# A change to a kernel

A Trainium2 kernel in Tile. Each change is traced through the code before it is run; then its result is given, and at the end why.

## The inputs

From the reference program:

~~~python
D_MODEL = 2048
BATCH = 1
SEQ = 256
DEPTH = 2
HEAD_DIM = 128
N_HEADS = D_MODEL // HEAD_DIM
BRANCH_WIDTH = N_HEADS * HEAD_DIM
DSWA_PATTERNS = ((128, 1), (512, 4), (2048, 16))
N_GROUPS = 3
DSWA_QBLOCK = 128
MOBA_BLOCK = 256
MOBA_TOPK = 3
MOBA_QCHUNK = 16
N_MIXERS = 2
N_A = (DEPTH + 1) // 2
N_B = DEPTH // 2
A_IN_WIDTH = (3 * N_GROUPS + 1) * BRANCH_WIDTH
B_IN_WIDTH = 4 * BRANCH_WIDTH
EPS = 1e-6
NEG = -1e30
kernel_name = "hybrid_dilated_moba_adaln_trunk"
_drawn_inputs = setup_inputs
def setup_inputs(seed: int = 0) -> dict:
    key = jax.random.key(seed)
    ks = jax.random.split(key, 10)
    f32 = jnp.float32
    x = jax.random.normal(ks[0], (BATCH, SEQ, D_MODEL), f32)
    c = jax.random.normal(ks[1], (BATCH, D_MODEL), f32)
    norm_w = 1.0 + 0.02 * jax.random.normal(ks[2], (DEPTH, D_MODEL), f32)
    mod_w = jax.random.normal(ks[3], (DEPTH, D_MODEL, 3 * D_MODEL), f32) * (0.5 * D_MODEL ** -0.5)
    mod_b = 0.02 * jax.random.normal(ks[4], (DEPTH, 3 * D_MODEL), f32)
    a_w_in = jax.random.normal(ks[5], (N_A, D_MODEL, A_IN_WIDTH), f32) * D_MODEL ** -0.5
    a_w_out = jax.random.normal(ks[6], (N_A, BRANCH_WIDTH, D_MODEL), f32) * BRANCH_WIDTH ** -0.5
    b_w_in = jax.random.normal(ks[7], (N_B, D_MODEL, B_IN_WIDTH), f32) * D_MODEL ** -0.5
    b_w_out = jax.random.normal(ks[8], (N_B, BRANCH_WIDTH, D_MODEL), f32) * BRANCH_WIDTH ** -0.5
    final_norm_w = 1.0 + 0.02 * jax.random.normal(ks[9], (D_MODEL,), f32)
    return {"x": x, "c": c, "norm_w": norm_w, "mod_w": mod_w, "mod_b": mod_b,
            "a_w_in": a_w_in, "a_w_out": a_w_out, "b_w_in": b_w_in, "b_w_out": b_w_out,
            "final_norm_w": final_norm_w}
def setup_inputs(seed=0):
    import zlib
    import numpy as np
    out = dict(_drawn_inputs(seed))
    spreads = {}
    factors = {'norm_w': 8.0, 'mod_b': 4.903, 'final_norm_w': 2.791}
    for name, (base, spread) in spreads.items():
        noise = np.random.default_rng([zlib.crc32(name.encode()), seed]).standard_normal(out[name].shape)
        drawn = base * np.exp(spread * noise) if base else spread * noise
        out[name] = __import__('jax').numpy.asarray(drawn.astype(out[name].dtype))
    for name, factor in factors.items():
        out[name] = (out[name] * factor).astype(out[name].dtype)
    return out
~~~

## The kernel

This version passes the check below.

~~~python
import math
from contextlib import ExitStack
import numpy as np
import concourse.bass as bass
import concourse.tile as tile
from concourse import mybir
from concourse.masks import make_identity
from concourse._compat import with_exitstack
F32 = mybir.dt.float32
F32R = mybir.dt.float32r
AF = mybir.ActivationFunctionType
ALU = mybir.AluOpType
AX = mybir.AxisListType
P = 128
S = 256
D = 2048
KC = D // P
H = 16
DH = 128
EPS = 1e-6
SCALE = DH ** -0.5
GC = 512
NB = 4
SLOPES = [2.0 ** (-8.0 * (i + 1) / H) for i in range(H)]
MASKED = -1.0e33
def distance_masks():
    m = np.arange(P)
    def block(tq, tk, rule):
        d = (2 * m[:, None] + tq) - (2 * m[None, :] + tk)
        return np.where(rule(d), -d.astype(np.float32), np.float32(MASKED)).astype(np.float32)
    near = lambda d: (d >= 0) & (d <= 128)
    every = lambda n: (lambda d: (d >= 0) & (d % n == 0))
    causal = lambda d: d >= 0
    cols = [block(0, 0, near), block(0, 1, near), block(0, 0, every(4)), block(0, 0, every(16)),
            block(1, 0, near), block(1, 1, near)]
    cols += [block(tq, tk, causal) for tq in range(2) for tk in range(2)]
    return np.ascontiguousarray(np.concatenate(cols, axis=1))
@with_exitstack
def trunk_kernel(ctx: ExitStack, tc: tile.TileContext, x, c, norm_w, mod_w, mod_b, a_w_in, a_w_out,
                 b_w_in, b_w_out, final_norm_w, dmask, out):
    nc = tc.nc
    pool = lambda name, bufs, **k: ctx.enter_context(tc.tile_pool(name=name, bufs=bufs, **k))
    const = pool("const", 1)
    hpool = pool("hpool", 1)
    ypool = pool("ypool", 1)
    rawp = pool("rawp", 5)
    wp = pool("wp", NB)
    tp = pool("tp", 3)
    ptp = pool("ptp", 2)
    tmpp = pool("tmpp", 1)
    maccp = pool("maccp", 2)
    small = pool("small", 4)
    actp = pool("actp", 1)
    PS = bass.MemoryType.PSUM
    ps_acc = pool("ps_acc", 2, space=PS)
    ps_s = pool("ps_s", 1, space=PS)
    ps_t = pool("ps_t", 1, space=PS)
    ps_o = pool("ps_o", 1, space=PS)
    ps_y = pool("ps_y", 1, space=PS)
    ctx.enter_context(tc.manual_schedule())
    x_v = x[0].rearrange("(m a) d -> m a d", a=2)
    out_v = out[0].rearrange("(m a) d -> m a d", a=2)
    xnT = [ypool.tile([P, 8, S], F32, name=f"xnT{i}", tag=f"y{i}") for i in range(2)]
    xin = [ypool.tile([P, D], F32, name=f"xin{i}", tag=f"y{2 + i}") for i in range(2)]
    rows = tp.tile([P, 512], F32, name="t")
    rows_c, rows_n, rows_b, cs = rows[:KC, 0:P], rows[:2 * KC, P:2 * P], rows[:96, 2 * P:3 * P], rows[:KC, 3 * P:]
    nc.scalar.dma_start(rows_c, c.rearrange("o (k p) -> (o k) p", p=P))
    nc.scalar.dma_start(rows_n, norm_w.rearrange("l (k p) -> (l k) p", p=P))
    nc.scalar.dma_start(rows_b, mod_b.rearrange("l (k p) -> (l k) p", p=P))
    gate = const.tile([P, D], F32, name="gate")
    dm = const.tile([P, 10 * P], F32, name="dm")
    ident = const.tile([P, P], F32, name="ident")
    make_identity(nc, ident)
    ones = const.tile([P, P], F32, name="ones")
    nc.gpsimd.memset(ones, 1.0)
    nhalf = const.tile([P, 2], F32, name="nhalf")
    nc.gpsimd.memset(nhalf, -0.5)
    ccT = const.tile([P, KC], F32, name="ccT")
    nwT = const.tile([P, 2 * KC], F32, name="nwT")
    mbT = const.tile([P, 96], F32, name="mbT")
    abB = const.tile([P, 2 * KC], F32, name="abB")
    ssp = const.tile([P, 8], F32, name="ssp")
    nc.scalar.activation(cs, rows_c, AF.Silu)
    pst = ps_t.tile([P, 512], F32, name="pst", tag="t")
    nc.tensor.transpose(pst[:, 0:KC], cs, ident[:KC, :KC])
    nc.vector.tensor_copy(ccT, pst[:, 0:KC])
    psn = ps_y.tile([P, 512], F32, name="py", tag="yt")
    nc.tensor.transpose(psn[:, 16:48], rows_n, ident[:32, :32])
    nc.tensor.transpose(psn[:, 48:144], rows_b, ident[:96, :96])
    nc.vector.tensor_copy(nwT, psn[:, 16:48])
    nc.vector.tensor_copy(mbT, psn[:, 48:144])
    for l in range(2):
        m1 = mbT[:, 48 * l + 16:48 * l + 32]
        nc.vector.tensor_scalar(m1, m1, 1.0, None, op0=ALU.add)
    slots = {}
    def slot(i, name, dtype=F32):
        if i < 12:
            return actp.tile([P, 1024], dtype, name=name, tag=f"a{i}")
        y = 2 + (i - 12) // 2
        if i % 2 == 0:
            slots[y] = ypool.tile([P, 2048], F32, name=f"ext{y}", tag=f"y{y}")
        return slots[y][:, (i % 2) * 1024:(i % 2 + 1) * 1024]
    def mac(acc, raw, kc, first):
        if first:
            nc.vector.tensor_scalar(acc, raw, ccT[:, kc:kc + 1], None, op0=ALU.mult)
        else:
            nc.vector.scalar_tensor_tensor(acc, raw, ccT[:, kc:kc + 1], acc, op0=ALU.mult, op1=ALU.add)
    STRIPS = [1, 2, 2, 2, 1]
    strip_acc = {}
    start_ps = ps_t.tile([P, 512], F32, name="pst", tag="t")
    start_acc = maccp.tile([P, 1024], F32, name="macc", tag="macc")
    def start_unit(u):
        part, i = 1 - u // 4, u % 4
        raw = rawp.tile([P, 4, 256], F32, name="raw", tag="raw")
        src = mod_w[0, i * 512:(i + 1) * 512, part * D:part * D + 256]
        nc.sync.dma_start(raw, src.rearrange("(c p) n -> p c n", p=P))
        for k in range(4):
            kc = 4 * i + k
            if u < 4 or u > 5:
                mac(start_acc[:, part * 256:(part + 1) * 256], raw[:, k], kc, (u, k) in ((0, 0), (6, 0)))
                continue
            for b in range(2):
                nc.tensor.matmul(start_ps[:, b:b + 1], raw[:, k, b * P:(b + 1) * P], ccT[:, kc:kc + 1],
                                 start=u == 4 and k == 0 and b == 0, stop=False, skip_group_check=True)
    def start_sums():
        for n in (2, 3, 0, 1):
            nc.tensor.matmul(start_ps[:, n:n + 1], start_acc[:, n * P:(n + 1) * P], ones[:, 0:1], start=False,
                             stop=True, skip_group_check=True)
        return start_ps
    def strip_unit(s, u):
        w = 256 * STRIPS[s]
        n = 1024 // w
        part, i = divmod(u, KC // n)
        if u == 0:
            strip_acc[s] = maccp.tile([P, 1024], F32, name="macc", tag="macc")
        raw = rawp.tile([P, n, w], F32, name="raw", tag="raw")
        n0 = part * D + sum(STRIPS[:s]) * 256
        nc.sync.dma_start(raw, mod_w[0, i * n * P:(i + 1) * n * P, n0:n0 + w].rearrange("(c p) n -> p c n", p=P))
        for k in range(n):
            mac(strip_acc[s][:, part * w:(part + 1) * w], raw[:, k], i * n + k, i == 0 and k == 0)
    piece_acc = {}
    def piece_unit(layer, part, half, kc):
        key = (layer, part, half)
        if kc == 0:
            piece_acc[key] = maccp.tile([P, 1024], F32, name="macc", tag="macc")
        raw = rawp.tile([P, 1024], F32, name="raw", tag="raw")
        n0 = part * D + half * 1024
        nc.sync.dma_start(raw, mod_w[layer, kc * P:(kc + 1) * P, n0:n0 + 1024])
        mac(piece_acc[key], raw, kc, kc == 0)
    def column_sums(acc, n):
        pc = ps_t.tile([P, 512], F32, name="pst", tag="t")
        for b in range(n):
            nc.tensor.matmul(pc[:, b:b + 1], acc[:, b * P:(b + 1) * P], ones[:, 0:1], start=True, stop=True)
        return pc
    def gate_end(layer, half, n):
        pg = ps_t.tile([P, 512], F32, name="pst", tag="t")
        nc.tensor.matmul(pg, ones, piece_acc[layer, 2, half][:, n * 512:(n + 1) * 512], start=True, stop=True)
        g = gate[:, half * 1024 + n * 512:half * 1024 + (n + 1) * 512]
        nc.vector.tensor_tensor(g, g, pg, op=ALU.add)
    def piece_end(layer, part, half):
        pc = column_sums(piece_acc[layer, part, half], 8)
        k0 = half * 8
        mb = mbT[:, 48 + part * 16 + k0:48 + part * 16 + k0 + 8]
        dst = abB[:, part * 16 + k0:part * 16 + k0 + 8]
        nc.vector.tensor_tensor(dst, pc[:, 0:8], mb, op=ALU.add)
        if part == 1:
            nc.vector.tensor_tensor(dst, dst, nwT[:, 16 + k0:16 + k0 + 8], op=ALU.mult)
    def add_piece(i0, i1, layer, part, half):
        for kc in range(KC):
            at(i0 + kc * (i1 - i0) // KC, piece_unit, layer, part, half, kc)
        if part == 2:
            at(i1 + 4, gate_end, layer, half, 0)
            at(i1 + 5, gate_end, layer, half, 1)
        else:
            at(i1 + 4, piece_end, layer, part, half)
    def load_gate(layer):
        row = mod_b[layer:layer + 1, 2 * D:3 * D]
        nc.gpsimd.dma_start(gate, row.to_broadcast([P, D]))
    def rstd_of(ss, n):
        r = small.tile([P, 2], F32, name="rstd")
        nc.gpsimd.tensor_scalar(r[:, :n], ss, 1.0 / D, EPS, op0=ALU.mult, op1=ALU.add)
        nc.gpsimd.tensor_tensor(r[:, :n], r[:, :n], nhalf[:, :n], op=ALU.pow)
        return r
    def split(dst, src):
        hi = dst[:, :, 0]
        nc.scalar.activation(hi, src, AF.Copy)
        nc.vector.tensor_tensor(dst[:, :, 1], src, hi.bitcast(F32), op=ALU.subtract)
    start_r = []
    def start_rstd(tt):
        nc.sync.dma_start(xin[tt], x_v[:, tt])
        ss = small.tile([P, 2], F32, name="ss0")
        sq = tmpp.tile([P, 1024], F32, name="sq", tag="tmp")
        for i in range(2):
            nc.scalar.activation(sq, xin[tt][:, i * 1024:(i + 1) * 1024], AF.Square, accum_out=ss[:, i:i + 1])
        st = small.tile([P, 1], F32, name="ss1")
        nc.gpsimd.tensor_tensor(st, ss[:, 0:1], ss[:, 1:2], op=ALU.add)
        start_r.append(rstd_of(st, 1))
    def start_scale(g, tt):
        xc = xin[tt][:, g * 512:(g + 1) * 512]
        nc.scalar.activation(xc, xc, AF.Copy, scale=start_r[tt][:, 0:1])
    def start_transpose(g, tt):
        pt = (ps_s, ps_o)[tt].tile([P, 512], F32, name="pxt", tag="so"[tt])
        for b in range(4):
            k = 4 * g + b
            nc.tensor.transpose(pt[:, b * P:(b + 1) * P], xin[tt][:, k * P:(k + 1) * P], ident)
        nc.scalar.activation(xnT[g // 2][:, 4 * (g % 2):4 * (g % 2) + 4, tt * P:(tt + 1) * P],
                             pt.rearrange("p (k t) -> p k t", k=4), AF.Copy)
    hA = hpool.tile([P, KC, 2, S], F32R, name="hA", tag="h")
    def strip_end(s):
        n = 2 * STRIPS[s]
        k0 = 2 * sum(STRIPS[:s])
        pc = column_sums(strip_acc[s], 2 * n) if s else start_sums()
        ab = small.tile([P, 8], F32, name="ab")
        nc.vector.tensor_tensor(ab[:, 4:4 + n], pc[:, n:2 * n], mbT[:, 16 + k0:16 + k0 + n], op=ALU.add)
        nc.vector.tensor_tensor(ab[:, 4:4 + n], ab[:, 4:4 + n], nwT[:, k0:k0 + n], op=ALU.mult)
        nc.vector.tensor_tensor(ab[:, 0:n], pc[:, 0:n], mbT[:, k0:k0 + n], op=ALU.add)
        hf = tmpp.tile([P, 4, S], F32, name="hf", tag="tmp")
        for b in range(n):
            k = k0 + b
            src = xnT[k // 8][:, k % 8]
            nc.scalar.activation(hA[:, k, 0], src, AF.Identity, scale=ab[:, 4 + b:5 + b], bias=ab[:, b:b + 1])
            nc.vector.tensor_scalar(hf[:, b], src, ab[:, 4 + b:5 + b], ab[:, b:b + 1], op0=ALU.mult, op1=ALU.add)
            nc.vector.tensor_tensor(hA[:, k, 1], hf[:, b], hA[:, k, 0].bitcast(F32), op=ALU.subtract)
    def moving(ps, st, kcs, w, tts, first, last):
        wh, wl = w
        for tt in tts:
            for i, kc in enumerate(kcs):
                o = ps[:, tt * GC:(tt + 1) * GC]
                hi, lo = (st(kc)[:, n, tt * P:(tt + 1) * P] for n in range(2))
                f, l = first and i == 0, last and i == len(kcs) - 1
                nc.tensor.matmul(o, hi, wh[:, i], start=f, stop=False, skip_group_check=True)
                nc.tensor.matmul(o, hi, wl[:, i], start=False, stop=False, skip_group_check=True)
                nc.tensor.matmul(o, lo, wh[:, i], start=False, stop=l, skip_group_check=True)
    def stationary(ps, st, kcs, w, first, last):
        wh, wl = w
        for h in range(4):
            o = ps[:, h * S:(h + 1) * S]
            for i, kc in enumerate(kcs):
                f, l = first and i == 0 and h % 2 == 0, last and i == len(kcs) - 1
                hi, lo = st(kc)[:, 0, :], st(kc)[:, 1, :]
                wc = slice(h * P, (h + 1) * P)
                nc.tensor.matmul(o, wh[:, i, wc], hi, start=f, stop=False, skip_group_check=True)
                nc.tensor.matmul(o, wh[:, i, wc], lo, start=False, stop=False, skip_group_check=True)
                nc.tensor.matmul(o, wl[:, i, wc], hi, start=False, stop=l, skip_group_check=True)
    units, steps, tasks, first_tasks, conv = [], [], {}, {}, {}
    def add_unit(w, u, n0, hold=None, after=-1):
        src = w[u * 256:(u + 1) * 256, n0:n0 + GC].rearrange("(c p) n -> p c n", p=P)
        units.append({"src": src, "hold": hold, "after": after, "first": None, "last": None})
        return len(units) - 1
    def add_step(n, pe):
        i = len(steps)
        steps.append((n, pe))
        if units[n]["first"] is None:
            units[n]["first"] = i
        units[n]["last"] = i
        return i
    def at(i, f, *a):
        tasks.setdefault(i, []).append((f, a))
    def at_once(i, f, *a):
        first_tasks.setdefault(i, []).append((f, a))
    to_finish = []
    def convert(n):
        raw = rawp.tile([P, 2, GC], F32, name="raw", tag="raw")
        nc.sync.dma_start(raw, units[n]["src"])
        if units[n]["hold"] is None:
            wh = wp.tile([P, 2, GC], F32R, name="wh")
            wl = wp.tile([P, 2, GC], F32R, name="wl")
        else:
            wh, wl = (slot(i, "held", F32R).rearrange("p (c n) -> p c n", c=2) for i in units[n]["hold"])
        nc.scalar.activation(wh, raw, AF.Copy)
        to_finish.append((raw, wh, wl))
        conv[n] = (wh, wl)
    def finish_converts():
        for raw, wh, wl in to_finish:
            nc.vector.tensor_tensor(wl, raw, wh.bitcast(F32), op=ALU.subtract)
        to_finish.clear()
    def plan_conversions():
        ring, held, e, plan = [], {}, -1, {}
        for n, u in enumerate(units):
            if u["hold"] is None:
                free = max(u["after"], units[ring[-NB]]["last"] if len(ring) >= NB else -1)
                ring.append(n)
            else:
                free = max(u["after"], held.get(u["hold"][0], -1))
                held[u["hold"][0]] = u["last"]
            e = max(e, free, u["first"] - 8)
            plan.setdefault(e, []).append(n)
        return plan
    groups = {}
    def group_ps(key):
        if key not in groups:
            groups[key] = ps_acc.tile([P, 1024], F32, name="acc", tag="acc")
        return groups[key]
    act = {}
    ys = {}
    def act_of(l, j, p):
        if (l, j, p) not in act:
            act[l, j, p] = slot(slot_of(l, j, p), f"act{l}{j}{p}")
        return act[l, j, p]
    def heads_of(l, j, p):
        return act[l, j, p].rearrange("p (h t) -> p h t", h=4)
    def tokens_of(l, j, p, hh):
        return act[l, j, p].rearrange("p (a n) -> p a n", a=2)[:, :, hh * P:(hh + 1) * P]
    def y_of(l, j):
        if (l, j) not in ys:
            ys[l, j] = ypool.tile([P, 4, 2, S], F32R, name=f"y{l}{j}", tag=f"y{j}")
        return ys[l, j]
    def bias_exp(ps, dmc, slope, n, t, l):
        w = 512 // n
        nc.vector.scalar_tensor_tensor(t, dmc, slope / SCALE, ps, op0=ALU.mult, op1=ALU.add)
        m = small.tile([P, 2], F32, name="m")
        nc.vector.tensor_reduce(m[:, :n], t.rearrange("p (n w) -> p n w", n=n), axis=AX.X, op=ALU.max)
        nm = small.tile([P, 2], F32, name="nm")
        nc.vector.tensor_scalar(nm[:, :n], m[:, :n], -SCALE, None, op0=ALU.mult)
        for i in range(n):
            nc.scalar.activation(t[:, i * w:(i + 1) * w], t[:, i * w:(i + 1) * w], AF.Exp, bias=nm[:, i:i + 1],
                                 scale=SCALE, accum_out=l[:, i:i + 1])
    def transpose_p(t):
        pt = ps_t.tile([P, 512], F32, name="pst", tag="t")
        for b in range(4):
            nc.tensor.transpose(pt[:, b * P:(b + 1) * P], t[:, b * P:(b + 1) * P], ident)
        pT = ptp.tile([P, 4, P], F32, name="pT")
        nc.scalar.activation(pT, pt.rearrange("p (b q) -> p b q", b=4), AF.Copy)
        return pT
    def item_a(j, hh, tt, base, offsets):
        st = {}
        head = 4 * j + hh
        tok = slice(tt * P, (tt + 1) * P)
        blocks = [(0, slice(0, S)), (1, tok), (2, tok)]
        order = blocks if tt == 0 else blocks[1:] + blocks[:1]
        def s0():
            ps = ps_s.tile([P, 512], F32, name="pss", tag="s")
            n = 0
            for g, ks in order:
                w = ks.stop - ks.start
                nc.tensor.matmul(ps[:, n:n + w], heads_of("A", j, f"q{g}")[:, hh, tok],
                                 heads_of("A", j, f"k{g}")[:, hh, ks], start=True, stop=True)
                n += w
            st["t"] = tp.tile([P, 512], F32, name="t")
            st["l"] = small.tile([P, 2], F32, name="l", bufs=8)
            bias_exp(ps, dm[:, 256 * tt:256 * tt + 512], SLOPES[head], 1, st["t"], st["l"])
        def s1():
            st["pT"] = transpose_p(st["t"])
        def s2():
            po = ps_o.tile([P, 512], F32, name="po", tag="o")
            vs = []
            for g, ks in order:
                vs += [tokens_of("A", j, f"v{g}", hh)[:, a] for a in ((0, 1) if g == 0 else (tt,))]
            for n, vv in enumerate(vs):
                nc.tensor.matmul(po[:, 0:P], st["pT"][:, n], vv, start=n == 0, stop=n == 3)
            rl = small.tile([P, 2], F32, name="rl")
            nc.vector.reciprocal(rl[:, 0:1], st["l"][:, 0:1])
            st["y"] = small.tile([P, 2, P], F32, name="ysb", bufs=3)
            nc.vector.scalar_tensor_tensor(st["y"][:, 0], po[:, 0:P], rl[:, 0:1], tokens_of("A", j, "z", hh)[:, tt],
                                           op0=ALU.mult, op1=ALU.mult)
        def s3():
            py = ps_y.tile([P, 512], F32, name="py", tag="yt")
            nc.tensor.transpose(py[:, 0:P], st["y"][:, 0], ident)
            split(y_of("A", j)[:, hh:hh + 1, :, tok], py[:, None, 0:P])
        for n, f in zip(offsets, (s0, s1, s2, s3)):
            at(base + n, f)
    def item_b(j, hh, base, offsets):
        st = {}
        head = 4 * j + hh
        def s0():
            ps = ps_s.tile([P, 512], F32, name="pss", tag="s")
            for tt in range(2):
                nc.tensor.matmul(ps[:, tt * S:(tt + 1) * S], heads_of("B", j, "q")[:, hh, tt * P:(tt + 1) * P],
                                 heads_of("B", j, "k")[:, hh], start=True, stop=True)
            st["t"] = tp.tile([P, 512], F32, name="t")
            st["l"] = small.tile([P, 2], F32, name="l", bufs=8)
            bias_exp(ps, dm[:, 768:1280], SLOPES[head], 2, st["t"], st["l"])
        def s1():
            st["pT"] = transpose_p(st["t"])
        def s2():
            v, z = tokens_of("B", j, "v", hh), tokens_of("B", j, "z", hh)
            po = ps_o.tile([P, 512], F32, name="po", tag="o")
            for tt in range(2):
                for a in range(2):
                    nc.tensor.matmul(po[:, tt * P:(tt + 1) * P], st["pT"][:, 2 * tt + a], v[:, a],
                                     start=a == 0, stop=a == 1)
            rl = small.tile([P, 2], F32, name="rl")
            nc.vector.reciprocal(rl, st["l"])
            st["y"] = small.tile([P, 2, P], F32, name="ysb", bufs=3)
            for tt in range(2):
                nc.vector.scalar_tensor_tensor(st["y"][:, tt], po[:, tt * P:(tt + 1) * P], rl[:, tt:tt + 1],
                                               z[:, tt], op0=ALU.mult, op1=ALU.mult)
        def s3():
            py = ps_y.tile([P, 512], F32, name="py", tag="yt")
            for tt in range(2):
                nc.tensor.transpose(py[:, tt * P:(tt + 1) * P], st["y"][:, tt], ident)
            split(y_of("B", j)[:, hh:hh + 1], py[:, None, 0:S])
        for n, f in zip(offsets, (s0, s1, s2, s3)):
            at(base + n, f)
    PARTS = ["v0", "v1", "v2", "z", "q0", "k0", "q1", "k1", "q2", "k2"]
    PARTS_B = ["v", "z", "q", "k"]
    COL = {"z": 9}
    for g in range(3):
        COL[f"q{g}"], COL[f"k{g}"], COL[f"v{g}"] = 3 * g, 3 * g + 1, 3 * g + 2
    COL_B = {"q": 0, "k": 1, "v": 2, "z": 3}
    SLOTS_A = [list(range(10)), [10, 11, 12, 13, 14, 15, 0, 1, 2, 3],
               [4, 5, 6, 7, 8, 9, 10, 11, 0, 1], [2, 3, 4, 5, 6, 7, 8, 9, 10, 11]]
    XI = [0, 1, 2, 3]
    HOLD = [(4, 5), (6, 7), (8, 9), (10, 11)]
    EARLY = 6
    def slot_of(l, j, p):
        return SLOTS_A[j][PARTS.index(p)] if l == "A" else 4 + (4 * j + PARTS_B.index(p)) % 8
    wA, wB = a_w_in[0], b_w_in[0]
    st_a = lambda kc: hA[:, kc]
    def product(p, key, st, n, u, first, last):
        def pe():
            kcs = (2 * u, 2 * u + 1)
            if p[0] in "qk":
                stationary(group_ps(key), st, kcs, conv[n], first, last)
            else:
                moving(group_ps(key), st, kcs, conv[n], (0, 1), first, last)
        return add_step(n, pe)
    def evac_partial(key, s):
        _, l, j, p = key
        dst, ps = act_of(l, j, p), groups[key]
        if s == 0:
            nc.scalar.activation(dst, ps, AF.Copy)
        else:
            nc.vector.tensor_tensor(dst, dst, ps, op=ALU.add)
    def evac(l, j, p):
        nc.scalar.activation(act_of(l, j, p), groups[l, j, p], AF.Silu if p[0] == "z" else AF.Copy)
    def silu_in_place(l, j, p):
        nc.scalar.activation(act[l, j, p], act[l, j, p], AF.Silu)
    first_parts = [(0, p) for p in PARTS] + [(1, p) for p in PARTS[:EARLY]]
    u0 = 0
    for s, width in enumerate(STRIPS):
        i0 = len(steps)
        for j, p in first_parts:
            for u in range(u0, u0 + width):
                n = add_unit(wA, u, COL[p] * D + j * GC)
                i = product(p, (s, "A", j, p), st_a, n, u, u == u0, u == u0 + width - 1)
            at_once(i, evac_partial, (s, "A", j, p), s)
            if s == len(STRIPS) - 1 and p == "z":
                at(i + 1, silu_in_place, "A", j, p)
        u0 += width
        if s < len(STRIPS) - 1:
            loads = 8 * STRIPS[s + 1]
            for t in range(loads):
                at(i0 + t * (len(steps) - i0 - 5) // loads, strip_unit, s + 1, t)
            at(len(steps) - 3, strip_end, s + 1)
    first_end = len(steps)
    for i in range(6):
        at(2 * i, start_scale, 1 + i // 2, i % 2)
        at(2 * i + 2, start_transpose, 1 + i // 2, i % 2)
    for j in range(1, 4):
        i0 = len(steps)
        for i in range(8):
            base = i0 + i if j == 1 else i0 + 1 + 2 * i
            item_a(j - 1, i // 2, i % 2, base, (0, 2, 4, 6))
        for n, p in enumerate(PARTS[EARLY:] if j == 1 else PARTS):
            for u in range(8):
                m = add_unit(wA, u, COL[p] * D + j * GC)
                i = product(p, ("A", j, p), st_a, m, u, u == 0, u == 7)
            at_once(i + 6 if j == 1 and n == 0 else i, evac, "A", j, p)
    at(first_end - 60, load_gate, 0)
    at(first_end - 50, lambda: nc.gpsimd.dma_start(dm, dmask))
    pieces = [(0, 2, 0), (0, 2, 1), (1, 0, 0), (1, 0, 1), (1, 1, 0), (1, 1, 1)]
    span = (first_end + 16, len(steps) - 8)
    for n, piece in enumerate(pieces):
        add_piece(*(span[0] + (n + k) * (span[1] - span[0]) // len(pieces) for k in range(2)), *piece)
    def out_steps(l, w, epilogue, hold):
        w = w[0]
        st = lambda kc: ys[l, kc // 4][:, kc % 4]
        def step(g, u, n=None, tts=(0, 1)):
            n = add_unit(w, u, g * GC) if n is None else n
            def pe():
                moving(group_ps(("o", l, g)), st, (2 * u, 2 * u + 1), conv[n], tts, u == 0, u == 7)
            return add_step(n, pe)
        b0 = len(steps)
        for g in range(2):
            for u in range(6):
                step(g, u)
        for u in (6, 7):
            for g in range(2):
                i = step(g, u)
                if u == 7:
                    at_once(i, epilogue, g, (0, 1))
        for u in range(8):
            i = step(2, u)
        at_once(i, epilogue, 2, (0, 1))
        both = 0 if hold else 4
        for u in range(both):
            step(3, u)
        ns = {u: add_unit(w, u, 3 * GC, HOLD[u] if hold and u < 4 else None, b0 + 12 if hold else -1) for u in range(both, 8)}
        for u in range(both, 8):
            mid = step(3, u, ns[u], (0,))
        at_once(mid, epilogue, 3, (0,))
        for u in range(both, 8):
            i = step(3, u, ns[u], (1,))
        at_once(i, epilogue, 3, (1,))
        return b0, mid, i
    X = {}
    def load_x(g):
        X[g] = slot(XI[g], f"x{g}").rearrange("p (a n) -> p a n", a=2)
        nc.gpsimd.dma_start(X[g], x_v[:, :, g * GC:(g + 1) * GC])
    def epilogue(l):
        def f(g, tts):
            ps = groups["o", l, g].rearrange("p (a n) -> p a n", a=2)
            tmp = tmpp.tile([P, 2, GC], F32, name="tmp", tag="tmp")
            for tt in tts:
                nc.vector.tensor_tensor(tmp[:, tt], ps[:, tt], gate[:, g * GC:(g + 1) * GC], op=ALU.mult)
            for tt in tts:
                nc.vector.tensor_tensor(X[g][:, tt], X[g][:, tt], tmp[:, tt], op=ALU.add)
                nc.scalar.activation(tmp[:, tt], X[g][:, tt], AF.Square,
                                     accum_out=ssp[:, tt * 4 + g:tt * 4 + g + 1])
        return f
    def total_rstd(tt):
        st = small.tile([P, 1], F32, name="ss1")
        nc.vector.tensor_reduce(st, ssp[:, tt * 4:tt * 4 + 4], axis=AX.X, op=ALU.add)
        return rstd_of(st, 1)
    b0, mid, last = out_steps("A", a_w_out, epilogue("A"), True)
    for i in range(8):
        item_a(3, i // 2, i % 2, b0 + i, (0, 2, 4, 6))
    at(b0 - 10, load_x, 0)
    at(b0 - 10, load_x, 1)
    at(b0 + 12, load_x, 2)
    at(b0 + 12, load_x, 3)
    hB_box = []
    rB, hfB = {}, {}
    def norm_b(tt):
        r = total_rstd(tt)
        rB[tt] = small.tile([P, P], F32, name="diag", bufs=2)
        nc.scalar.activation(rB[tt], ident, AF.Copy, scale=r[:, 0:1])
    def norm_transpose(tt, g):
        if not hB_box:
            hB_box.append(hpool.tile([P, KC, 2, S], F32R, name="hB", tag="h"))
        pt = (ps_s, ps_o)[g % 2].tile([P, 512], F32, name="pxt", tag="so"[g % 2])
        for b in range(4):
            nc.tensor.matmul(pt[:, b * P:(b + 1) * P], X[g][:, tt, b * P:(b + 1) * P], rB[tt], start=True, stop=True)
        hf = tp.tile([P, 4, P], F32, name="t")
        hs = tmpp.tile([P, 2, P], F32, name="hs", tag="tmp")
        n = 3 - g % 2
        for b in range(4):
            k = 4 * g + b
            src, a, s = pt[:, b * P:(b + 1) * P], abB[:, 16 + k:17 + k], abB[:, k:k + 1]
            if b < n:
                nc.vector.tensor_scalar(hf[:, b], src, a, s, op0=ALU.mult, op1=ALU.add)
            else:
                nc.scalar.activation(hs[:, b - n], src, AF.Identity, scale=a, bias=s)
        hfB[tt, g] = (n, hf[:, :n], hs[:, :4 - n])
    def norm_split(tt, g):
        n, hf, hs = hfB[tt, g]
        split(hB_box[0][:, 4 * g:4 * g + n, :, tt * P:(tt + 1) * P], hf)
        split(hB_box[0][:, 4 * g + n:4 * g + 4, :, tt * P:(tt + 1) * P], hs)
    for tt, i in enumerate((mid, last)):
        at_once(i, norm_b, tt)
        for g, n in enumerate((4, 5, 6, 8)):
            at_once(i + n, norm_transpose, tt, g)
            at(i + n, norm_split, tt, g)
    st_b = lambda kc: hB_box[0][:, kc]
    for j in range(4):
        i0 = len(steps)
        if j:
            for i in range(4):
                item_b(j - 1, i, i0 + 1 + 4 * i, (0, 2, 4, 6))
        for p in PARTS_B:
            col = COL_B[p] * D + j * GC
            if j == 0 and p == "v":
                ns = [add_unit(wB, u, col, HOLD[u] if u < 4 else None)
                      for u in range(8)]
                for tt in range(2):
                    for u, n in enumerate(ns):
                        def pe(n=n, u=u, tt=tt, key=("B", j, p)):
                            moving(group_ps(key), st_b, (2 * u, 2 * u + 1), conv[n], (tt,), u == 0, u == 7)
                        i = add_step(n, pe)
            else:
                for u in range(8):
                    i = product(p, ("B", j, p), st_b, add_unit(wB, u, col), u, u == 0, u == 7)
            at_once(i, evac, "B", j, p)
        if j == 0:
            at(i0, load_gate, 1)
        if j in (1, 2):
            add_piece(i0, i0 + 32, 1, 2, j - 1)
    b0, mid, last = out_steps("B", b_w_out, epilogue("B"), False)
    for i in range(4):
        item_b(3, i, b0 + 2 * i, (0, 2, 4, 6))
    fw = []
    def load_fw():
        for i in range(2):
            fw.append(slot(4 + i, f"fw{i}"))
            nc.gpsimd.dma_start(fw[i], final_norm_w[None, i * 1024:(i + 1) * 1024].to_broadcast([P, 1024]))
    at(b0, load_fw)
    def times_fw(g, tt):
        f = fw[g // 2][:, (g % 2) * GC:(g % 2 + 1) * GC]
        nc.vector.tensor_tensor(X[g][:, tt], X[g][:, tt], f, op=ALU.mult)
    def finish(tt):
        r = total_rstd(tt)
        for g in range(4):
            o = X[g][:, tt]
            if g == 3:
                f = fw[1][:, GC:]
                nc.vector.scalar_tensor_tensor(o, o, r[:, 0:1], f, op0=ALU.mult, op1=ALU.mult)
            elif g == 1:
                nc.scalar.activation(o, o, AF.Copy, scale=r[:, 0:1])
            else:
                nc.vector.tensor_scalar(o, o, r[:, 0:1], None, op0=ALU.mult)
            (nc.scalar if g % 2 else nc.sync).dma_start(out_v[:, tt, g * GC:(g + 1) * GC], o)
    for n in range(6):
        at(mid - 5 + n, times_fw, n // 2, n % 2)
    at_once(mid, finish, 0)
    at_once(last, finish, 1)
    plan = plan_conversions()
    for u in range(8):
        start_unit(u)
        if u in (1, 2):
            start_rstd(u - 1)
        if u == 6:
            for tt in range(2):
                start_scale(0, tt)
                start_transpose(0, tt)
    strip_end(0)
    for n in plan.get(-1, []):
        convert(n)
    finish_converts()
    for i, (n, pe) in enumerate(steps):
        pe()
        for f, a in first_tasks.get(i, []):
            f(*a)
        finish_converts()
        for m in plan.get(i, []):
            convert(m)
        for f, a in tasks.get(i, []):
            f(*a)
_INS = ["x", "c", "norm_w", "mod_w", "mod_b", "a_w_in", "a_w_out", "b_w_in", "b_w_out", "final_norm_w"]
_OUTS = [((1, S, D), "float32")]
def kernel(**inputs):
    import numpy as _np
    import concourse.bacc as _bacc
    import concourse.tile as _tile
    from concourse import mybir as _mybir
    from concourse.bass_utils import run_bass_kernel_spmd as _run
    nc = _bacc.Bacc("TRN2", target_bir_lowering=False, num_devices=1)
    arrays, args = {}, []
    given = {name: _np.ascontiguousarray(inputs[name]) for name in _INS}
    given["dmask"] = distance_masks()
    for name, a in given.items():
        arrays[f"in_{name}_dram"] = a
        args.append(nc.dram_tensor(f"in_{name}_dram", a.shape, _mybir.dt.from_np(a.dtype), kind="ExternalInput").ap())
    for i, (shape, dtype) in enumerate(_OUTS):
        dt = _mybir.dt.from_np(_np.dtype(dtype))
        args.append(nc.dram_tensor(f"out_{i}_dram", shape, dt, kind="ExternalOutput").ap())
    with _tile.TileContext(nc) as tc:
        trunk_kernel(tc, *args)
    r = _run(nc, [arrays], core_ids=[0])
    return r.results[0]["out_0_dram"]
~~~

## The check

Each version is built for the chip and then run in the instruction-level simulator with its race detector on. The run must end, and the outputs must be finite and agree with the reference within bounds. A version can fail by a data race, a semaphore race, a deadlock, NaN or inf, wrong values, a read of memory that it has not written, or a refusal by the build. The simulator fills memory that was never written with NaN and refuses most reads of bytes that still belong to an earlier tile. Tile gives a tile its slot at its first write; tiles of one tag take their slots in the order in which the code first writes them, while other ready work may be reordered; a deadlock over slots is found when the kernel is built.

## Change 1, to the kernel above

~~~diff
--- before.py
+++ after.py
@@ -84,14 +84,15 @@
     pst = ps_t.tile([P, 512], F32, name="pst", tag="t")
     nc.tensor.transpose(pst[:, 0:KC], cs, ident[:KC, :KC])
     nc.vector.tensor_copy(ccT, pst[:, 0:KC])
-    psn = ps_y.tile([P, 512], F32, name="py", tag="yt")
-    nc.tensor.transpose(psn[:, 16:48], rows_n, ident[:32, :32])
-    nc.tensor.transpose(psn[:, 48:144], rows_b, ident[:96, :96])
-    nc.vector.tensor_copy(nwT, psn[:, 16:48])
-    nc.vector.tensor_copy(mbT, psn[:, 48:144])
-    for l in range(2):
-        m1 = mbT[:, 48 * l + 16:48 * l + 32]
-        nc.vector.tensor_scalar(m1, m1, 1.0, None, op0=ALU.add)
+    def start_rows():
+        psn = ps_y.tile([P, 512], F32, name="py", tag="yt")
+        nc.tensor.transpose(psn[:, 16:48], rows_n, ident[:32, :32])
+        nc.tensor.transpose(psn[:, 48:144], rows_b, ident[:96, :96])
+        nc.vector.tensor_copy(nwT, psn[:, 16:48])
+        nc.vector.tensor_copy(mbT, psn[:, 48:144])
+        for l in range(2):
+            m1 = mbT[:, 48 * l + 16:48 * l + 32]
+            nc.vector.tensor_scalar(m1, m1, 1.0, None, op0=ALU.add)
     slots = {}
     def slot(i, name, dtype=F32):
         if i < 12:
@@ -116,17 +117,16 @@
         nc.sync.dma_start(raw, src.rearrange("(c p) n -> p c n", p=P))
         for k in range(4):
             kc = 4 * i + k
-            if u < 4 or u > 5:
+            if u < 4 or 8 <= kc < 14:
                 mac(start_acc[:, part * 256:(part + 1) * 256], raw[:, k], kc, (u, k) in ((0, 0), (6, 0)))
                 continue
             for b in range(2):
                 nc.tensor.matmul(start_ps[:, b:b + 1], raw[:, k, b * P:(b + 1) * P], ccT[:, kc:kc + 1],
                                  start=u == 4 and k == 0 and b == 0, stop=False, skip_group_check=True)
-    def start_sums():
-        for n in (2, 3, 0, 1):
+    def start_sums(ns):
+        for n in ns:
             nc.tensor.matmul(start_ps[:, n:n + 1], start_acc[:, n * P:(n + 1) * P], ones[:, 0:1], start=False,
                              stop=True, skip_group_check=True)
-        return start_ps
     def strip_unit(s, u):
         w = 256 * STRIPS[s]
         n = 1024 // w
@@ -175,7 +175,7 @@
             at(i1 + 4, piece_end, layer, part, half)
     def load_gate(layer):
         row = mod_b[layer:layer + 1, 2 * D:3 * D]
-        nc.gpsimd.dma_start(gate, row.to_broadcast([P, D]))
+        (nc.gpsimd if layer else nc.sync).dma_start(gate, row.to_broadcast([P, D]))
     def rstd_of(ss, n):
         r = small.tile([P, 2], F32, name="rstd")
         nc.gpsimd.tensor_scalar(r[:, :n], ss, 1.0 / D, EPS, op0=ALU.mult, op1=ALU.add)
@@ -197,7 +197,10 @@
         start_r.append(rstd_of(st, 1))
     def start_scale(g, tt):
         xc = xin[tt][:, g * 512:(g + 1) * 512]
-        nc.scalar.activation(xc, xc, AF.Copy, scale=start_r[tt][:, 0:1])
+        if g:
+            nc.vector.tensor_scalar(xc, xc, start_r[tt][:, 0:1], None, op0=ALU.mult)
+        else:
+            nc.scalar.activation(xc, xc, AF.Copy, scale=start_r[tt][:, 0:1])
     def start_transpose(g, tt):
         pt = (ps_s, ps_o)[tt].tile([P, 512], F32, name="pxt", tag="so"[tt])
         for b in range(4):
@@ -209,7 +212,7 @@
     def strip_end(s):
         n = 2 * STRIPS[s]
         k0 = 2 * sum(STRIPS[:s])
-        pc = column_sums(strip_acc[s], 2 * n) if s else start_sums()
+        pc = column_sums(strip_acc[s], 2 * n) if s else start_ps
         ab = small.tile([P, 8], F32, name="ab")
         nc.vector.tensor_tensor(ab[:, 4:4 + n], pc[:, n:2 * n], mbT[:, 16 + k0:16 + k0 + n], op=ALU.add)
         nc.vector.tensor_tensor(ab[:, 4:4 + n], ab[:, 4:4 + n], nwT[:, k0:k0 + n], op=ALU.mult)
@@ -305,7 +308,8 @@
         if (l, j) not in ys:
             ys[l, j] = ypool.tile([P, 4, 2, S], F32R, name=f"y{l}{j}", tag=f"y{j}")
         return ys[l, j]
-    def bias_exp(ps, dmc, slope, n, t, l):
+    def bias_exp(ps, dmc, slope, n, t):
+        l = small.tile([P, 2], F32, name="l", bufs=8)
         w = 512 // n
         nc.vector.scalar_tensor_tensor(t, dmc, slope / SCALE, ps, op0=ALU.mult, op1=ALU.add)
         m = small.tile([P, 2], F32, name="m")
@@ -315,6 +319,14 @@
         for i in range(n):
             nc.scalar.activation(t[:, i * w:(i + 1) * w], t[:, i * w:(i + 1) * w], AF.Exp, bias=nm[:, i:i + 1],
                                  scale=SCALE, accum_out=l[:, i:i + 1])
+        return l
+    def normalize(t, l, n):
+        w = 512 // n
+        rl = small.tile([P, 2], F32, name="rl")
+        nc.vector.reciprocal(rl[:, :n], l[:, :n])
+        for i in range(n):
+            nc.vector.tensor_scalar(t[:, i * w:(i + 1) * w], t[:, i * w:(i + 1) * w], rl[:, i:i + 1], None,
+                                    op0=ALU.mult)
     def transpose_p(t):
         pt = ps_t.tile([P, 512], F32, name="pst", tag="t")
         for b in range(4):
@@ -337,26 +349,21 @@
                                  heads_of("A", j, f"k{g}")[:, hh, ks], start=True, stop=True)
                 n += w
             st["t"] = tp.tile([P, 512], F32, name="t")
-            st["l"] = small.tile([P, 2], F32, name="l", bufs=8)
-            bias_exp(ps, dm[:, 256 * tt:256 * tt + 512], SLOPES[head], 1, st["t"], st["l"])
+            st["l"] = bias_exp(ps, dm[:, 256 * tt:256 * tt + 512], SLOPES[head], 1, st["t"])
         def s1():
+            normalize(st["t"], st["l"], 1)
+        def s2():
             st["pT"] = transpose_p(st["t"])
-        def s2():
+        def s3():
             po = ps_o.tile([P, 512], F32, name="po", tag="o")
             vs = []
             for g, ks in order:
                 vs += [tokens_of("A", j, f"v{g}", hh)[:, a] for a in ((0, 1) if g == 0 else (tt,))]
             for n, vv in enumerate(vs):
-                nc.tensor.matmul(po[:, 0:P], st["pT"][:, n], vv, start=n == 0, stop=n == 3)
-            rl = small.tile([P, 2], F32, name="rl")
-            nc.vector.reciprocal(rl[:, 0:1], st["l"][:, 0:1])
-            st["y"] = small.tile([P, 2, P], F32, name="ysb", bufs=3)
-            nc.vector.scalar_tensor_tensor(st["y"][:, 0], po[:, 0:P], rl[:, 0:1], tokens_of("A", j, "z", hh)[:, tt],
-                                           op0=ALU.mult, op1=ALU.mult)
-        def s3():
-            py = ps_y.tile([P, 512], F32, name="py", tag="yt")
-            nc.tensor.transpose(py[:, 0:P], st["y"][:, 0], ident)
-            split(y_of("A", j)[:, hh:hh + 1, :, tok], py[:, None, 0:P])
+                nc.tensor.matmul(po[:, 0:P], vv, st["pT"][:, n], start=n == 0, stop=n == 3)
+            y = small.tile([P, S], F32, name="ysb", bufs=2)
+            nc.vector.tensor_tensor(y[:, 0:P], po[:, 0:P], heads_of("A", j, "z")[:, hh, tok], op=ALU.mult)
+            split(y_of("A", j)[:, hh:hh + 1, :, tok], y[:, None, 0:P])
         for n, f in zip(offsets, (s0, s1, s2, s3)):
             at(base + n, f)
     def item_b(j, hh, base, offsets):
@@ -368,28 +375,21 @@
                 nc.tensor.matmul(ps[:, tt * S:(tt + 1) * S], heads_of("B", j, "q")[:, hh, tt * P:(tt + 1) * P],
                                  heads_of("B", j, "k")[:, hh], start=True, stop=True)
             st["t"] = tp.tile([P, 512], F32, name="t")
-            st["l"] = small.tile([P, 2], F32, name="l", bufs=8)
-            bias_exp(ps, dm[:, 768:1280], SLOPES[head], 2, st["t"], st["l"])
+            st["l"] = bias_exp(ps, dm[:, 768:1280], SLOPES[head], 2, st["t"])
         def s1():
+            normalize(st["t"], st["l"], 2)
+        def s2():
             st["pT"] = transpose_p(st["t"])
-        def s2():
-            v, z = tokens_of("B", j, "v", hh), tokens_of("B", j, "z", hh)
+        def s3():
+            v = tokens_of("B", j, "v", hh)
             po = ps_o.tile([P, 512], F32, name="po", tag="o")
             for tt in range(2):
                 for a in range(2):
-                    nc.tensor.matmul(po[:, tt * P:(tt + 1) * P], st["pT"][:, 2 * tt + a], v[:, a],
+                    nc.tensor.matmul(po[:, tt * P:(tt + 1) * P], v[:, a], st["pT"][:, 2 * tt + a],
                                      start=a == 0, stop=a == 1)
-            rl = small.tile([P, 2], F32, name="rl")
-            nc.vector.reciprocal(rl, st["l"])
-            st["y"] = small.tile([P, 2, P], F32, name="ysb", bufs=3)
-            for tt in range(2):
-                nc.vector.scalar_tensor_tensor(st["y"][:, tt], po[:, tt * P:(tt + 1) * P], rl[:, tt:tt + 1],
-                                               z[:, tt], op0=ALU.mult, op1=ALU.mult)
-        def s3():
-            py = ps_y.tile([P, 512], F32, name="py", tag="yt")
-            for tt in range(2):
-                nc.tensor.transpose(py[:, tt * P:(tt + 1) * P], st["y"][:, tt], ident)
-            split(y_of("B", j)[:, hh:hh + 1], py[:, None, 0:S])
+            y = small.tile([P, S], F32, name="ysb", bufs=2)
+            nc.vector.tensor_tensor(y, po[:, 0:S], heads_of("B", j, "z")[:, hh], op=ALU.mult)
+            split(y_of("B", j)[:, hh:hh + 1], y[:, None])
         for n, f in zip(offsets, (s0, s1, s2, s3)):
             at(base + n, f)
     PARTS = ["v0", "v1", "v2", "z", "q0", "k0", "q1", "k1", "q2", "k2"]
@@ -410,7 +410,7 @@
     def product(p, key, st, n, u, first, last):
         def pe():
             kcs = (2 * u, 2 * u + 1)
-            if p[0] in "qk":
+            if p[0] != "v":
                 stationary(group_ps(key), st, kcs, conv[n], first, last)
             else:
                 moving(group_ps(key), st, kcs, conv[n], (0, 1), first, last)
@@ -446,19 +446,19 @@
     first_end = len(steps)
     for i in range(6):
         at(2 * i, start_scale, 1 + i // 2, i % 2)
-        at(2 * i + 2, start_transpose, 1 + i // 2, i % 2)
+        at(2 * i + 1, start_transpose, 1 + i // 2, i % 2)
     for j in range(1, 4):
         i0 = len(steps)
         for i in range(8):
             base = i0 + i if j == 1 else i0 + 1 + 2 * i
-            item_a(j - 1, i // 2, i % 2, base, (0, 2, 4, 6))
+            item_a(j - 1, i // 2, i % 2, base, (0, 1, 2, 4))
         for n, p in enumerate(PARTS[EARLY:] if j == 1 else PARTS):
             for u in range(8):
                 m = add_unit(wA, u, COL[p] * D + j * GC)
                 i = product(p, ("A", j, p), st_a, m, u, u == 0, u == 7)
             at_once(i + 6 if j == 1 and n == 0 else i, evac, "A", j, p)
     at(first_end - 60, load_gate, 0)
-    at(first_end - 50, lambda: nc.gpsimd.dma_start(dm, dmask))
+    at(first_end - 50, lambda: nc.sync.dma_start(dm, dmask))
     pieces = [(0, 2, 0), (0, 2, 1), (1, 0, 0), (1, 0, 1), (1, 1, 0), (1, 1, 1)]
     span = (first_end + 16, len(steps) - 8)
     for n, piece in enumerate(pieces):
@@ -515,7 +515,7 @@
         return rstd_of(st, 1)
     b0, mid, last = out_steps("A", a_w_out, epilogue("A"), True)
     for i in range(8):
-        item_a(3, i // 2, i % 2, b0 + i, (0, 2, 4, 6))
+        item_a(3, i // 2, i % 2, b0 + i, (0, 1, 2, 4))
     at(b0 - 10, load_x, 0)
     at(b0 - 10, load_x, 1)
     at(b0 + 12, load_x, 2)
@@ -557,7 +557,7 @@
         i0 = len(steps)
         if j:
             for i in range(4):
-                item_b(j - 1, i, i0 + 1 + 4 * i, (0, 2, 4, 6))
+                item_b(j - 1, i, i0 + 1 + 4 * i, (0, 1, 2, 4))
         for p in PARTS_B:
             col = COL_B[p] * D + j * GC
             if j == 0 and p == "v":
@@ -578,7 +578,7 @@
             add_piece(i0, i0 + 32, 1, 2, j - 1)
     b0, mid, last = out_steps("B", b_w_out, epilogue("B"), False)
     for i in range(4):
-        item_b(3, i, b0 + 2 * i, (0, 2, 4, 6))
+        item_b(3, i, b0 + 2 * i, (0, 1, 2, 4))
     fw = []
     def load_fw():
         for i in range(2):
@@ -609,12 +609,20 @@
         start_unit(u)
         if u in (1, 2):
             start_rstd(u - 1)
-        if u == 6:
-            for tt in range(2):
-                start_scale(0, tt)
-                start_transpose(0, tt)
+            start_scale(0, u - 1)
+        if u == 3:
+            start_transpose(0, 0)
+        if u == 5:
+            start_transpose(0, 1)
+            start_rows()
+            start_sums((2, 3))
+    early = plan.pop(-1)
+    for n in early[:2]:
+        convert(n)
+    finish_converts()
+    start_sums((0, 1))
     strip_end(0)
-    for n in plan.get(-1, []):
+    for n in early[2:]:
         convert(n)
     finish_converts()
     for i, (n, pe) in enumerate(steps):
~~~

### Trace

1. The diff, in order.
   - `start_rows()` wraps the norm/bias transposes (`ps_y` "yt", `nwT`, `mbT`, `rows`).
   - `start_unit` sends kc 8..13 of part 0 to `mac` and the rest to PE. `start_sums(ns)` takes columns and returns nothing.
   - `load_gate(0)` and the `dm` load move to the sync queue.
   - `start_scale` uses VectorE for g > 0.
   - `strip_end(0)` reads `start_ps`.
   - `bias_exp` allocates and returns `l`; `normalize` is new (tag "rl", in place on `t`).
   - `item_a`/`item_b` swap the `po` matmul operands, drop the "yt" transpose, read z through `heads_of`, and use "ysb" with bufs=2.
   - `product` makes z stationary.
   - Offsets become (0,1,2,4); start transposes move to step 2i+1.
   - The prologue order changes and the early converts are split.

2. `start_rows` is called at u=5. Does anything read `nwT` or `mbT` earlier? The first reader is `strip_end(0)`, after the u loop. `rows` sits in `tp` tag "t"; the next tile of that tag is an item's `t` at step `first_end`, so the transposes have read `rows` long before. `ps_y` has no other writer now. Each name is written before its first read.

3. Coverage of kc in part 0 (u=4..7, i=u%4): u=4 gives kc 0..3 and u=5 gives 4..7, both on PE. u=6 gives 8..11 by `mac`. u=7 gives 12,13 by `mac` and 14,15 on PE. `first` is true at (6,0), so acc columns 0..255 are initialised. Part 1 (u=0..3) goes entirely to columns 256..511, first at (0,0). Every kc is counted exactly once.

4. Bits in the `start_ps` bank: `start=True` occurs only at u=4, k=0, b=0. The Trainium skill's page "PSUM — Partial Sum Buffer" says this clears the bits of the whole bank in the quadrants written, and that a matmul without it overwrites where the bit is clear. Column 1 therefore overwrites, then accumulates. `start_sums((2, 3))` at u=5 finds columns 2,3 clear and overwrites. The u=7 matmuls and `start_sums((0, 1))` find columns 0,1 set and add. No later start touches the bank before `strip_end(0)` reads it.

5. Could another tile of `ps_t` tag "t" (one slot) come between u=4 and `strip_end(0)`? The `ccT` transpose is earlier. `start_rows` uses `ps_y`, `start_transpose` uses `ps_s`/`ps_o`, and `convert` uses no PSUM. None intervenes, so no slot cycle forms.

6. Inputs to `start_sums`: columns 2,3 read acc 256..511, complete after u=3. Columns 0,1 read 0..255, complete after u=7, and their call follows the loop. The reads are in program order behind the macs, which Tile orders.

7. Start of x: u=1 runs `start_rstd(0)` and `start_scale(0,0)`; u=2 runs the same for tt=1. Transposes come at u=3 and u=5. `start_r[tt]` exists by then, and both halves of `xnT[0]` chunks 0..3 exist before `strip_end(0)`. For g=1..3, scales run at steps 0,2,..,10 and transposes at 1,3,..,11. `strip_end(1)` at step 13 needs k=2..5, available after step 3. Does ext2 or ext3 take y2/y3 too early? Part v2 of j=1 is evacuated at step 12 and q0 at 14; the last `xin` reads are at 9 (tt=0) and 11 (tt=1). No overlap.

8. Early converts: `plan[-1]` holds n=0..3 (n=4 waits for unit 0's last step, 0). `pop` returns four; two are converted, `finish_converts()` runs, then two more follow. `wp` has four buffers per tag, and `rawp` tiles are consumed in issue order. `conv[0]` exists before step 0.

9. Sync-queue loads: `gate` at `first_end-60` and `dm` at `first_end-50` have no earlier users, so SP does not block on them. Both are F32 to F32. The page "DMA: Bandwidth & Descriptors" ties only cast and accumulate to GpSimd, and lets a source repeat. One 8 KiB row to 128 partitions is far below 65,535 descriptors. `load_gate(1)` keeps its old queue. Legal.

10. Orientation of `po`: lhsT = vv [key, dh] and rhs = `pT[:, n]` [key, query], giving [dh, query]. z must be [dh, token]. `product` now tests `p[0] != "v"`, so z goes through `stationary`, whose output per head h is `w[:, wc].T @ hi`: [dh, 256 tokens] at columns h*256. `heads_of(...)[:, hh, tok]` picks exactly that. SiLU and partial adds are elementwise, so the layout does not matter there. The special-cased B j=0 branch is only "v", still token-major. The layouts agree.

11. Stationary bits for z: heads 0 and 2 carry start in their banks (256 columns × 4 B = 1 KiB each, two heads per bank). Heads 1 and 3 follow after the clear and overwrite first. In B j=0, z needs all 256 tokens of hB: its first step is last+17, while the last `norm_split` is at last+8. Complete.

12. Normalisation: A's single row sum covers 512 columns, and `normalize(...,1)` scales all 512. B scales two halves by `rl[:, 0]` and `rl[:, 1]`, matching `l`. Scaling by query row before the transpose equals scaling the output row afterwards. `reciprocal` reads only the `:n` columns that `accum_out` wrote, so A never touches the unwritten second column.

13. Rings at the densest spacing (base i0+i). At step X the order is s3 of item X-4, s2 of X-2, s1 of X-1, s0 of X. `pT` (2): X-4's is read before X-2's is written, leaving X-3 and X-2. `t` (3): X-2's is transposed before X's is written. `l` (8) lives one step. `ysb` (2) is written and split inside s3, and SBUF shrinks there.

14. Activation slots: v and z are read at +4. For A j=3 the last s3 is b0+11; `load_x(2)`/`load_x(3)` take slots 2,3 at b0+12, and held weights start no earlier than b0+12. y for heads 12,13 is needed at step b0+12, and all items finish at b0+11. For B, the last s3 is b0+6+4 = b0+10, also before the u=6 steps. `fw` takes slots 4,5 at b0, held last by B j=2 v and z, whose items ended a phase earlier. Earlier y writes at first_end+4 take y0, which `xnT[0]` left at the last `strip_end`.

15. Operands: `tensor_tensor(y, po, z)` has one PSUM input, and VectorE may read that. `split` now reads SBUF, with shapes [P,1,128] and [P,1,256] against matching destinations. `po` in B restarts the bank for tt=1 only after tt=0's group is complete; the clear removes bits, not data. `normalize` is VectorE in SBUF after ScalarE's exp, an ordinary tracked dependency.

16. Weighing: no step leads to a failure. The riskiest new access is z read as `heads_of(...)`, closed by `if p[0] != "v": stationary(...)`. Next is the interleaved `start_ps` accumulation, closed by its single start at u=4. The forecast is a pass.

Verdict before the run: it passes the check (chance of passing: 92 in 100).

### Result

The version passed the check.

## Why change 1 passed

A near version deadlocked:

~~~text
DeadlockException: Deadlock detected!
Tile ext2_701 (needed by I-702, InstActivation from kernel.py::419) is waiting for a slot of tag 'y2' of pool 'ypool' (bufs=1); all of that tag's slots are held by xin0_107.
Tile acc_767 (needed by I-768, InstMatmult from kernel.py::242) is waiting for a slot of tag 'acc' (without tag= or offset=, a tile's tag is its name) of pool 'ps_acc' (bufs=2); all of that tag's slots are held by acc_688, acc_709.
[cut]
~~~

From that version to this one:

~~~diff
--- before.py
+++ after.py
@@ -198,5 +198,8 @@
     def start_scale(g, tt):
         xc = xin[tt][:, g * 512:(g + 1) * 512]
-        nc.scalar.activation(xc, xc, AF.Copy, scale=start_r[tt][:, 0:1])
+        if g:
+            nc.vector.tensor_scalar(xc, xc, start_r[tt][:, 0:1], None, op0=ALU.mult)
+        else:
+            nc.scalar.activation(xc, xc, AF.Copy, scale=start_r[tt][:, 0:1])
     def start_transpose(g, tt):
         pt = (ps_s, ps_o)[tt].tile([P, 512], F32, name="pxt", tag="so"[tt])
@@ -442,8 +445,7 @@
             at(len(steps) - 3, strip_end, s + 1)
     first_end = len(steps)
-    for g, i in ((1, 4), (2, 18), (3, 50)):
-        for tt in range(2):
-            at(i + 3 * tt, start_scale, g, tt)
-            at(i + 3 * tt + 2, start_transpose, g, tt)
+    for i in range(6):
+        at(2 * i, start_scale, 1 + i // 2, i % 2)
+        at(2 * i + 1, start_transpose, 1 + i // 2, i % 2)
     for j in range(1, 4):
         i0 = len(steps)
~~~

The deciding place is the reuse of `xin[0]`'s slot, tag "y2", which has one buffer. Part v2 of j=1 has slot 12, so its first write, by `evac_partial` at step 12, is also the first write of `ext2`. That write waits until every read of `xin[0]` has finished, and in this version all of them stand before it. `at(2 * i + 1, start_transpose, 1 + i // 2, i % 2)` puts the tt=0 transposes at steps 1, 5 and 9, and the tt=1 transposes at 3, 7 and 11. `ext3` is not written until step 14.

The near version used `((1, 4), (2, 18), (3, 50))`, which puts the tt=0 scales for g=2 and g=3 at 18 and 50 and their transposes at 20 and 52. The message shows the `ext2_701` activation waiting on y2, held by `xin0_107`. The reads that would free it stand later in the code, with their scales and copies on the same ScalarE behind that activation. The matmul for `acc_767` waits on accumulators `acc_688` and `acc_709`; likely one is the accumulator the blocked activation must evacuate. The deciding rule, from the message and the code, is that a one-buffer tag frees only after its holder's last access. Moving the scales to VectorE while keeping the late schedule is not run; the transposes at 20 and 52, which also read `xin[0]`, would still come after the step-12 activation and the waiting matmul.

On a chip. No chip run of this version is shown, and a pass in the simulator leaves that open.

The trace in hindsight. The forecast was right. Step 7 decided it: it set the last `xin` reads at 9 and 11 against the y2 and y3 takeovers at 12 and 14, and the recount agrees. One detail in step 14 is false: "which `xnT[0]` left at the last `strip_end`". `xnT[0]` holds chunks 0 to 7, and the strips cover 0-1, 2-5, 6-9, 10-13 and 14-15, so its last reader is `strip_end(2)`; it is `xnT[1]` that lasts until `strip_end(4)`. The y0 takeover stays safe. The pass settles, for the checker, the doubts about slot order, the swapped product's layout and the interleaved `start_ps` sums.

To carry over. When the reads of a tile in a one-buffer tag are rescheduled, count the step of its last read against the step of the next tile's first write on that tag, including writes reached through a slot helper such as `slot(12)`.
